# A change to a kernel

A Trainium2 kernel in Tile. Each change is traced through the code before it is run; then its result is given, and at the end why.

## The inputs

From the reference program:

~~~python
D_MODEL = 1024
BATCH = 1
SEQ = 256
DEPTH = 1
MIX_WIDTH = D_MODEL
HEAD_DIM = 64
SWA_Q_HEADS = 8
SWA_KV_HEADS = 2
SWA_GROUP = SWA_Q_HEADS // SWA_KV_HEADS
WINDOW = 128
BLOCK = 128
DIFF_HEADS = 4
DIFF_VDIM = 2 * HEAD_DIM
Q_BLOCK = 128
SWA_Q_COLS = SWA_Q_HEADS * HEAD_DIM
SWA_KV_COLS = SWA_KV_HEADS * HEAD_DIM
DIFF_QK_COLS = DIFF_HEADS * 2 * HEAD_DIM
DIFF_V_COLS = DIFF_HEADS * DIFF_VDIM
IN_COLS = SWA_Q_COLS + 2 * SWA_KV_COLS + 2 * DIFF_QK_COLS + DIFF_V_COLS
SWA_OUT = SWA_Q_HEADS * HEAD_DIM
DIFF_OUT = DIFF_HEADS * DIFF_VDIM
MEM_LEN = 256
CROSS_HEADS = 4
CROSS_HEAD_DIM = D_MODEL // CROSS_HEADS
D_FF = 4 * D_MODEL
ROPE_THETA = 10000.0
NORM_EPS = 1e-5
DEPTH_2 = 2
D_FF_2 = 2816
N_EVEN = (DEPTH_2 + 1) // 2
N_ODD = DEPTH_2 // 2
N_ADA = 9
EPS = 1e-6
NEG_INF = -1e30
CONV_WIDTH = 512
CONV_GROUPS = 8
CONV_TAPS = 3
MLA_HEADS = 8
MLA_NOPE = 64
MLA_ROPE = 32
MLA_V = 64
Q_LORA = 256
KV_LORA = 128
HY_IN = 3 * CONV_WIDTH + Q_LORA + KV_LORA + MLA_ROPE
def setup_inputs(seed=0):
    out = dict(first_inputs(seed))
    for name, value in second_inputs(seed + 1).items():
        if name != "x":
            out[name + "_2"] = value
    return out
def setup_inputs(seed=0):
    import zlib
    import numpy as np
    out = dict(_drawn_inputs(seed))
    spreads = {}
    factors = {'g_mix': 3.006,
     'sinks': 7.919,
     'lambda_q1': 3.711,
     'lambda_k2': 8.0,
     'g_diff': 4.324,
     'g_cross': 8.0,
     'g_mem': 8.0,
     'g_mlp': 3.185,
     'g_final': 2.747,
     'norm_g_2': 5.022,
     'final_g_2': 8.43,
     'hy_q_norm_2': 60.353,
     'hy_kv_norm_2': 64.0,
     'nsa_cmp_pe_2': 57.976,
     'nsa_gate_b_2': 64.0,
     'nsa_cmp_w1_2': 3.115}
    for name, (base, spread) in spreads.items():
        noise = np.random.default_rng([zlib.crc32(name.encode()), seed]).standard_normal(out[name].shape)
        drawn = base * np.exp(spread * noise) if base else spread * noise
        out[name] = __import__('jax').numpy.asarray(drawn.astype(out[name].dtype))
    for name, factor in factors.items():
        out[name] = (out[name] * factor).astype(out[name].dtype)
    return out
~~~

## The kernel

This version passes the check below. Parts that the changes do not touch are left out, as marked.

~~~python
import math
from collections import deque
from contextlib import ExitStack
import numpy as np
import concourse.bass as bass
import concourse.tile as tile
from concourse import mybir
import concourse._compat as _compat
def _warn_once_fixed(msg, *args, **kwargs):
    pass
_compat.warn_once_per_call_stack = _warn_once_fixed
_compat.log.warn_once_per_call_stack = _warn_once_fixed
F = mybir.dt.float32
R = mybir.dt.float32r
B16 = mybir.dt.bfloat16
I32 = mybir.dt.int32
AF = mybir.ActivationFunctionType
OP = mybir.AluOpType
AX = mybir.AxisListType
P = 128
S = 256
D = 1024
KD = D // P
# ... lines 24 to 28 left out
SPLIT_AHEAD = 3
LEAD = 2
def _tiles(w):
    K, M = w.shape
    return w.reshape(K // P, P, M // P, P).transpose(0, 2, 1, 3)
def _units(seq):
    T, _, n = seq.shape
# ... lines 36 to 39 left out
def pack_pairs(w):
    t = _tiles(w)
    K, M = t.shape[:2]
# ... lines 43 to 47 left out
def pack_rows(w, kk):
    K, M = w.shape
# ... lines 50 to 58 left out
def layout(i):
# ... lines 60 to 96 left out
    uq = g("hy_w_uq_2")[0].reshape(256, 8, 96)
    uq = np.concatenate([uq, np.zeros((256, 8, 32), np.float32)], 2).reshape(256, 8 * P)
    a["hy_uq"] = pack_pairs(uq)
    ukv = g("hy_w_ukv_2")[0].reshape(P, 8, P)
# ... lines 101 to 131 left out
def constants():
# ... lines 133 to 154 left out
    inv = np.zeros((P, 2), np.float32)
    inv[:, 0] = f64[p % 32]
    inv[64:96, 1] = f16[(r - 64) % 16]
    sgn = np.zeros((P, 2), np.float32)
    sgn[:, 0] = np.where(p % 64 < 32, -1.0, 1.0)
    sgn[64:96, 1] = np.where(r - 64 < 16, -1.0, 1.0)
    parts = [eye, perm64, permM, kz,
             np.where(ok, 0.0, NEG).reshape(P, 32), ok.reshape(P, 32), inv, sgn]
    join = lambda xs: np.ascontiguousarray(np.concatenate([x.astype(np.float32) for x in xs], 1))
    return join(parts), join([caus, prev, caus, vz.reshape(P, 512)])
class Slices:
    def __init__(self, sizes):
        self.at, o = {}, 0
        for n, s in sizes:
            self.at[n] = (o, o + s)
            o += s
        self.size = o
COLP = Slices([("c", 8), ("g_mix", 8), ("g_cross", 8), ("g_mem", 8), ("g_mlp", 8), ("g_final", 8),
               ("final_g", 8), ("norm_g", 48), ("ada_b", 144), ("conv", 12), ("q_norm", 2),
               ("kv_norm", 1), ("g_diff", 1), ("pe", 32), ("w2k", 128), ("w2v", 128)])
ROWP = Slices([("sinks", 8), ("lq1", 64), ("lk1", 64), ("lq2", 64), ("lk2", 64), ("gate_b", 48)])
# ... lines 176 to 183 stand in the diff
        if j >= len(b) or (i < len(a) and i * len(b) <= j * len(a)):
            out.append(a[i])
            i += 1
        else:
            out.append(b[j])
            j += 1
    return out
class Kernel:
    def __init__(self, tc, ctx, dram, out):
        self.tc, self.nc, self.dram, self.out = tc, tc.nc, dram, out
        pool = lambda n, b, **k: ctx.enter_context(tc.tile_pool(name=n, bufs=b, **k))
        self.const = pool("const", 1)
        self.work = pool("work", 2)
        self.gp = pool("gp", 64)
# ... lines 198 to 204 stand in the diff
        return self.work.tile(shape, dt, name=name, tag=tag or name, bufs=bufs)
    def t(self, name, shape=None, dt=F):
        return self.work.tile(shape or [P, S], dt, name=name, tag="t", bufs=9)
    def c(self, name, shape, dt=F):
# ... lines 209 to 214 stand in the diff
        self.flip ^= 1
        if self.flip:
# ... lines 217 to 219 left out
    def split(self, hi, lo, src):
        self.act(hi, src)
        self.nc.vector.tensor_tensor(lo, src, hi.bitcast(F), OP.subtract)
    def mm(self, out, lhsT, rhs, start=True, stop=True):
# ... lines 224 to 231 left out
    def stream_init(self, steps):
        entries, seen, nreg = [], None, 0
        for s in steps:
# ... lines 235 to 238 left out
            if s.sub is not None:
                entries[-1][3].append(s.sub)
        self.order = sorted(range(len(entries)), key=lambda e: entries[e][0])
        self.entries = entries
        self.live, self.raws, self.next_dma = 0, {}, 0
        self.subs = [(e, n, len(x[3])) for e, x in enumerate(entries) for n in range(len(x[3]))]
        self.next_split = 0
        self.parts = {}
    def issue(self, upto=RAW_BUFS):
        while self.live < upto and self.next_dma < len(self.order):
            e = self.order[self.next_dma]
            name, idx = self.entries[e][1]
            src = self.dram[name]
            n = src.shape[-1]
            t = self.rawp.tile([P, 2048], F, name="raw", tag="raw")
            self.nc.sync.dma_start(t[:, :n], src[idx])
# ... lines 255 to 262 stand in the diff
                assert self.next_split > must
                break
            a, b = self.entries[e][3][n]
            hi = self.hp.tile([P, 1024], R, name="whi", tag="whi")
            lo = self.hp.tile([P, 1024], R, name="wlo", tag="wlo")
            self.split(hi[:, :b - a], lo[:, :b - a], self.raws[e][:, a:b])
            self.parts[self.next_split] = (hi, lo)
            if n == cnt - 1:
                del self.raws[e]
                self.live -= 1
            self.next_split += 1
            self.issue()
# ... lines 275 to 293 left out
    def pairs(self, name, x, kc, evac, unit0=0, npairs=None):
        steps, state = [], {}
# ... lines 296 to 298 left out
            def fn(hi, lo, s0=s0):
                for t in range(s0, s0 + sub_tiles):
                    pr, r = divmod(t, 2 * kc)
                    k, m = divmod(r, 2)
                    if r == 0:
                        state["ps"] = self.ps("mm", [P, 2, S], "mm")
                    o = (t - s0) * P
                    xh, xl = x[0](k), x[1](k)
                    self.mm3(state["ps"][:, m, :], (hi[:, o:o + P], lo[:, o:o + P]), (xh, xl),
                             start=r == 0, stop=k == kc - 1)
                    if r == 2 * kc - 1:
                        evac(pr, state["ps"])
# ... lines 311 to 313 left out
    def singles(self, name, x, kc, evac, nm=8):
        steps, state = [], {}
        for s0 in range(0, nm * kc, 8):
            def fn(hi, lo, s0=s0):
                for t in range(s0, s0 + 8):
                    m, k = divmod(t, kc)
                    if k == 0:
                        state["ps"] = self.ps("mm", [P, S], "mm")
                    o = (t - s0) * P
                    self.mm3(state["ps"], (hi[:, o:o + P], lo[:, o:o + P]), (x[0](k), x[1](k)),
                             start=k == 0, stop=k == kc - 1)
                    if k == kc - 1:
                        evac(m, state["ps"])
# ... lines 327 to 329 left out
    def rowsteps(self, name, x, width, evac, unit0=0, nk=8, kk=4, sub_k=2):
        steps, state = [], {}
        for k0 in range(0, nk, sub_k):
            def fn(hi, lo, k0=k0):
                if k0 == 0:
                    state["ps"] = [self.ps("mm", [P, 512], "mm") for _ in range(2)]
                for k in range(k0, k0 + sub_k):
                    o = (k - k0) * width
                    for tb in range(2):
                        t = slice(tb * P, tb * P + P)
                        self.mm3(state["ps"][tb][:, :width], (hi[:, o:o + width], lo[:, o:o + width]),
                                 (x[0](k)[:, t], x[1](k)[:, t]), start=k == 0, stop=k == nk - 1, swap=True)
                if k0 + sub_k == nk:
                    for tb in range(2):
                        evac(tb, state["ps"][tb])
# ... lines 345 to 347 left out
    def norm_part(self, st, c, n, xc, gain):
# ... lines 349 to 371 left out
    def norm_sum(self, st, width, eps):
        nc = self.nc
        two = "two" in st
        ps = self.ps("ssum", [P, 4], "O", bufs=1)
# ... lines 376 to 388 left out
        def diag(rr):
            dg = self.t("dg")
            for tb in range(2):
                nc.vector.tensor_scalar(dg[:, tb * P:tb * P + P], self.eye, rr[:, tb:tb + 1], None, op0=OP.mult)
            return dg
        rr = inverse(ps[:, 0:2], eps, "rr")
        if two:
            v = self.w("v2", [P, 2])
            nc.vector.tensor_mul(v, rr, rr)
            nc.vector.tensor_tensor(v, ps[:, 2:4], v, OP.mult)
# ... lines 399 to 403 left out
            st["dg"] = diag(rr)
    def norm_bc(self, st):
# ... lines 406 to 415 stand in the diff
                                               op0=OP.mult, op1=OP.mult)
            else:
                nc.vector.tensor_tensor(t, st["xg"][c], st["rb"], OP.mult)
# ... lines 419 to 435 stand in the diff
            steps.append(Step(part))
        steps += self.take(fill[0])
        steps.append(Step(lambda: self.norm_sum(st, width, eps)))
        steps += self.take(fill[1])
        def f2():
            self.norm_bc(st)
            self.norm_apply(st, n, shift, dst)
            if table is not None:
                self.nc.scalar.preload_act_table(table)
            if after is not None:
# ... lines 446 to 448 left out
        steps += self.take(fill[2])
        return steps
    def h_alloc(self):
        hi = self.work.tile([P, KD, S], R, name="hhi", tag="hhi", bufs=1)
        lo = self.work.tile([P, KD, S], R, name="hlo", tag="hlo", bufs=1)
        self.h = (hi, lo)
    def h_dst(self):
        def dst(c):
            if c == 0:
                self.h_alloc()
            return self.h[0][:, c, :], self.h[1][:, c, :]
        return dst
    def h_src(self):
        return (lambda k: self.h[0][:, k, :], lambda k: self.h[1][:, k, :])
    def take(self, n):
        out = []
        while self.fill and (n > 0 or self.fill[0].unit is None):
            s = self.fill.popleft()
            out.append(s)
            if s.unit is not None:
                n -= 1
        return out
    def take_all(self, r):
        out = []
        while self.fill and self.fill[0].tag <= r:
            out.append(self.fill.popleft())
        return out
    def ada_steps(self, l):
        st = {}
        steps = []
        M = self.M[l]
        def unit(u):
            def fn(raw):
                if u == 0:
                    st["ps"] = self.ps("ada", [P, 512], "ada", bufs=1)
                for b in range(4):
                    if u < 32:
                        r, k, w = u // 8, u % 8, 512
                        self.mm(st["ps"][32 * b:32 * b + 32, :], self.Z[:, k, 31 - r:63 - r],
                                raw[:, b * 512:(b + 1) * 512], start=u == 0, stop=u == 31)
                        continue
                    for kk in range(2):
                        k = 2 * (u - 32) + kk
# ... lines 492 to 502 stand in the diff
                if r == 4:
                    for g in range(4):
# ... lines 505 to 514 left out
                for s in (2 * r, 2 * r + 1):
                    if s in (1, 4, 7):
                        self.nc.vector.scalar_tensor_tensor(
                            M[:, s, :], M[:, s, :], 1.0, self.norm_g[:, l, s // 3, :],
                            op0=OP.add, op1=OP.mult)
                    elif s in (2, 8):
                        self.nc.vector.tensor_scalar(M[:, s, :], M[:, s, :], 0.5, None, op0=OP.mult)
            return fn
        for u in range(36):
            s = Step(unit(u), (f"ada{l}", u), raw=True)
# ... lines 525 to 534 stand in the diff
        if mask == "caus":
            self.mm(ps[:, 0:3:2, :], self.identb, self.mask[:, 0:3:2, :], start=True, stop=False)
        else:
            self.mm(ps, self.identb, self.mask, start=True, stop=False)
        self.mm(ps[:, 0, :], q[:, :P], kz[:, :P], start=False, stop=True)
        self.mm(ps[:, 1:3, :], q[:, P:], kz, start=False, stop=True)
        return ps
    def softmax(self, ps, sink=None, factor=None):
        nc = self.nc
        nm = self.w("nm", [P, 2], bufs=4)
# ... lines 545 to 547 left out
        if sink is not None:
# ... lines 549 to 559 left out
        if factor is not None:
            nc.vector.tensor_tensor(r, r, factor, OP.mult)
        return p, r
    def scale_p(self, p, r):
        nc = self.nc
        nc.vector.tensor_scalar(p[:, 0, :], p[:, 0, :], r[:, 0:1], None, op0=OP.mult)
        nc.vector.tensor_scalar(p[:, 1:3, :], p[:, 1:3, :], r[:, 1:2], None, op0=OP.mult)
    def transp(self, p):
        ps = self.ps("pT", [P, 3, P], "T")
        for s in range(3):
            self.nc.tensor.transpose(ps[:, s, :], p[:, s, :], self.eye)
        t = self.w("pTs", [P, 3 * P], bufs=3)
        self.copy(t, ps.rearrange("p a b -> p (a b)"))
        return t
    def pv(self, o, v0, v1, pT, start=True, stop=True):
# ... lines 575 to 581 stand in the diff
            rot = self.ps("rot", [P, S], "S")
            self.mm(rot, perm, raw)
            t1 = self.t("rt1")
            nc.vector.scalar_tensor_tensor(t1, raw, scale, C, op0=OP.mult, op1=OP.mult)
            t2 = self.t("rt2")
            nc.vector.scalar_tensor_tensor(t2, rot, scale, Sn, op0=OP.mult, op1=OP.mult)
            for rows, dst in outs:
                nc.vector.tensor_add(dst[rows], t1[rows], t2[rows])
        return fin
    def split_out(self, ps, name, scale=None):
        hi, lo = self.g(name + "h", R), self.g(name + "l", R)
        if scale is None:
            self.split(hi, lo, ps)
        else:
            self.act(hi, ps, AF.Copy, scale=scale)
# ... lines 597 to 603 left out
    def load_consts(self):
# ... lines 605 to 616 left out
        k = lambda n: cst[:, CST.at[n][0]:CST.at[n][1]]
        self.eye, self.perm64, self.permM = k("eye"), k("perm64"), k("permM")
        self.kzm, self.cadd, self.cmul = k("kz"), k("cadd"), k("cmul")
        self.inv, self.sgn = k("inv"), k("sgn")
# ... lines 621 to 628 left out
            nc.vector.memset(t, e)
            self.eps[e] = t
# ... lines 631 to 638 stand in the diff
        self.mtmp = []
        for n, e in ((0, 384), (384, 640), (640, 896)):
            t = self.w("mtmp", [P, 384], tag="p", bufs=4)
            nc.sync.dma_start(t[:, :e - n], self.dram["cstb"][:, n:e])
            self.mtmp.append((t, n, e))
        self.issue(4)
        self.mem = [self.g(f"mem{c}") for c in range(KD)]
        for c in range(KD):
            nc.sync.dma_start(self.mem[c], self.dram["memT"][:, c, :])
        self.issue()
    def late_consts(self):
# ... lines 650 to 652 left out
        for t, n, e in self.mtmp:
            nc.gpsimd.tensor_copy(mvf[:, n:e], t[:, :e - n])
# ... lines 655 to 689 stand in the diff
        self.sinks = self.row("sinks")
        self.nsinks = self.c("nsinks", [P, 8])
        nc.vector.tensor_scalar(self.nsinks, self.sinks, -1.0, None, op0=OP.mult)
        d = self.w("lam", [P, 2], bufs=1)
        for n in range(2):
            t = self.w("lamt", [P, 64], bufs=1)
            nc.vector.tensor_mul(t, self.row(f"lq{n + 1}"), self.row(f"lk{n + 1}"))
            nc.vector.tensor_reduce(d[:, n:n + 1], t, AX.X, OP.add)
        self.act(d, d, AF.Exp)
        self.lam = self.c("lamc", [P, 1])
        nc.vector.tensor_sub(self.lam, d[:, 0:1], d[:, 1:2])
        nc.vector.tensor_scalar(self.lam, self.lam, 0.8 - 0.6, None, op0=OP.add)
    def first_block(self):
        nc = self.nc
        steps = [Step(self.load_consts)]
        st = {}
        xs = lambda c: self.x[:, c, :]
        gcol = lambda n: (lambda c: self.col(n)[:, c:c + 1])
# ... lines 708 to 726 stand in the diff
        C = lambda: self.tab[0]
# ... lines 728 to 737 left out
        def fin_in(pr):
            def fn():
# ... lines 740 to 750 left out
                for m in range(2):
# ... lines 752 to 757 left out
                    else:
                        hd = 2 * (pr - 5) + m
                        for n in range(2):
# ... lines 761 to 767 stand in the diff
            for n in range(2):
                self.copy(vd[tb][n], ps[:, n * S:(n + 1) * S])
# ... lines 770 to 780 stand in the diff
            def fn():
                j, kv = hd % 4, hd // 4
                ps = self.scores(qr[j], kz[kv], mask="swa")
                p, r = self.softmax(ps, sink=hd)
                self.scale_p(p, r)
                sw[hd] = p
            return Step(fn)
        def sT(hd):
            def fn():
                sw[hd] = self.transp(sw[hd])
            return Step(fn)
# ... lines 792 to 798 stand in the diff
                    o[j] = self.split_out(sw["o"], "o")
            return Step(fn)
        heads = [(j, kv) for j in range(4) for kv in range(2)]
        att = []
        for n in range(8 + 4):
            if n < 8:
                att.append(sS(heads[n][0] + 4 * heads[n][1]))
            if 2 <= n < 10:
                att.append(sT(heads[n - 2][0] + 4 * heads[n - 2][1]))
# ... lines 808 to 817 stand in the diff
            def fn():
                ab = []
                for n in range(2):
                    ps = self.scores(qd[hd], kd[hd, n])
                    ab.append(self.softmax(ps, factor=None if n == 0 else self.lam.to_broadcast([P, 2])))
                (p0, r0), (p1, r1) = ab
                self.scale_p(p1, r1)
                nc.vector.scalar_tensor_tensor(p0[:, 0, :], p0[:, 0, :], r0[:, 0:1], p1[:, 0, :],
                                               op0=OP.mult, op1=OP.subtract)
                nc.vector.scalar_tensor_tensor(p0[:, 1:3, :], p0[:, 1:3, :], r0[:, 1:2], p1[:, 1:3, :],
                                               op0=OP.mult, op1=OP.subtract)
                df[hd] = p0
            return Step(fn)
        def dT(hd):
            def fn():
                df[hd] = self.transp(df[hd])
# ... lines 834 to 852 left out
        def dR():
# ... lines 854 to 862 left out
        def dO(hd):
            def fn():
                tp = self.ps("odT", [P, 2, P], "T")
                od = dall["o"][hd]
                for tb in range(2):
                    nc.tensor.transpose(tp[:, tb, :], od[:, tb * P:tb * P + P], self.eye)
                o[4 + hd] = self.split_out(tp.rearrange("p a b -> p (a b)"), "o", scale=self.gd)
            return Step(fn)
        def gd():
            self.gd = self.c("gd", [P, 1])
            nc.vector.tensor_scalar(self.gd, self.col("g_diff"), 0.8, None, op0=OP.mult)
        datt = [Step(gd)]
        for n in range(4 + 2):
            if n < 4:
                datt.append(dS(n))
            if 1 <= n < 5:
# ... lines 879 to 885 stand in the diff
                ck[2 * pr + m] = self.g("ck")
                self.copy(ck[2 * pr + m], ps[:, m, :])
        def evac_cv(half):
            def fn(tb, ps):
                for n in range(2):
                    t = cv[tb, 2 * half + n] = self.g("cv")
                    self.copy(t, ps[:, n * S:(n + 1) * S])
            return fn
# ... lines 894 to 900 stand in the diff
                if gate is None:
                    nc.vector.tensor_add(xc, ps, xc)
                else:
                    nc.vector.scalar_tensor_tensor(xc, ps, gate(m), xc, op0=OP.mult, op1=OP.add)
                self.norm_part(st, m, KD, xc, gain)
            return evac
# ... lines 907 to 913 stand in the diff
                t = cq[2 * pr + m] = self.g("cq")
                self.act(t, ps[:, m, :], AF.Copy, scale=1.0 / 16)
        cqs = self.pairs("w_cq", h, KD, evac_cq, npairs=4)
        xa = {}
        def xS(hd, tb):
            def fn():
                ps = self.ps("sc", [P, S], "S")
                for n in range(2):
                    self.mm(ps, cq[2 * hd + n][:, tb * P:tb * P + P], ck[2 * hd + n], start=n == 0, stop=n == 1)
                nm = self.w("nm", [P, 2], bufs=4)
                nc.vector.tensor_reduce(nm[:, 0:1], ps, AX.X, OP.max, negate=True)
                p = self.w("p", [P, 3, P], bufs=4).rearrange("p a b -> p (a b)")
                sm = self.w("sm", [P, 2], bufs=4)
                self.act(p[:, :S], ps, AF.Exp, bias=nm[:, 0:1], accum_out=sm[:, 0:1])
                r = self.w("r", [P, 2], bufs=4)
                nc.vector.reciprocal(r[:, 0:1], sm[:, 0:1])
                nc.vector.tensor_scalar(p[:, :S], p[:, :S], r[:, 0:1], None, op0=OP.mult)
                xa[hd, tb] = p
            return Step(fn)
        def xT(hd):
            def fn():
                tp = self.ps("pT", [P, 2, S], "T")
                for tb in range(2):
                    p = xa.pop((hd, tb))
                    for n in range(2):
                        nc.tensor.transpose(tp[:, n, tb * P:tb * P + P], p[:, n * P:(n + 1) * P], self.eye)
                xa[hd] = [self.g("xpT"), self.g("xpT")]
                for n in range(2):
                    self.copy(xa[hd][n], tp[:, n, :])
            return Step(fn)
        def xP(hd):
# ... lines 945 to 951 stand in the diff
            return Step(fn)
        xatt = []
        for n in range(4 + 2):
            if n < 4:
                xatt += [xS(n, 0), xS(n, 1)]
            if 1 <= n < 5:
# ... lines 958 to 968 stand in the diff
                t = self.t("ft")
# ... lines 970 to 976 left out
        mlp = self.pairs("w_up", h, KD, evac_up, npairs=16)
        M = self.M[0]
        def two():
            st["two"] = gcol("g_final")
# ... lines 981 to 988 stand in the diff
        def keep_x():
            rb = self.ps("rb1", [P, S], "S")
            self.mm(rb, self.ones, st["dg1"])
            for c in range(KD):
                nc.vector.scalar_tensor_tensor(xs(c), xs(c), self.col("g_final")[:, c:c + 1], rb,
# ... lines 994 to 1000 stand in the diff
        xs = lambda c: self.x[:, c, :]
        first = (l, f) == (0, 0)
        steps = self.norm_steps(st, KD, D, 1e-5 if first else 1e-6, lambda c: M[:, s0, c:c + 1], self.h_dst(),
                                fill=fill, table=AF.Silu, after=self.keep_x if first else None)
        nxt = {(0, 0): lambda c: self.M[0][:, 4, c:c + 1], (0, 1): lambda c: self.M[1][:, 1, c:c + 1],
               (1, 0): lambda c: self.M[1][:, 4, c:c + 1], (1, 1): lambda c: self.col("final_g")[:, c:c + 1]}[l, f]
        gg = self.gg
        def evac(pr, ps):
            s = self.t("ft")
            self.act(s, ps[:, 0, :], AF.Silu)
            nc.vector.tensor_mul(s, ps[:, 1, :], s)
# ... lines 1012 to 1018 stand in the diff
        st, nc = self.st, self.nc
        M = self.M[0]
        xs = lambda c: self.x[:, c, :]
        steps = self.norm_steps(st, KD, D, 1e-6, lambda c: M[:, 3, c:c + 1], self.h_dst(), fill=(1, 1, 2),
                                table=AF.Exp)
        h = self.h_src()
# ... lines 1025 to 1027 left out
        tab = lambda: self.tab[1]
        def evac_z(pr, ps):
            for m in range(2):
# ... lines 1031 to 1041 left out
                else:
# ... lines 1043 to 1050 left out
                    else:
# ... lines 1052 to 1055 left out
                        for j in (1, 2):
                            nc.vector.scalar_tensor_tensor(a, vp[:, j:j + S], cw(j), a, op0=OP.mult, op1=OP.add)
                        nc.vector.tensor_mul(a, src, a)
                        hi, lo = self.g("yh", R), self.g("yl", R)
                        self.split(hi, lo, a)
                        y[c] = (hi, lo)
        zs = self.pairs("hy_in", h, KD, evac_z, npairs=8)
        def kr_fin():
# ... lines 1064 to 1068 left out
        def kdst(c):
            ckvn[c] = (self.g("ckh", R), self.g("ckl", R))
# ... lines 1071 to 1078 stand in the diff
                pend[2 * pr + m] = self.rope(ps[:, m, :], *tab(), self.permM, scale)
        def fin_q(pr):
            def fn():
# ... lines 1082 to 1088 stand in the diff
                self.act(t[0:64], ps[0:64, m, :])
                nc.vector.tensor_copy(t[64:P], z["kr"][64:P])
        qsrc = (lambda k: cqn[k][0], lambda k: cqn[k][1])
        ksrc = (lambda k: ckvn[k][0], lambda k: ckvn[k][1])
        ukv = self.pairs("hy_ukv", ksrc, 1, evac_k, npairs=4)
        def fn_v(hi, lo):
            for tb in range(2):
                ps = self.ps("mm", [P, 512], "mm")
                t = slice(tb * P, tb * P + P)
                self.mm3(ps, (hi[:, :512], lo[:, :512]), (ksrc[0](0)[:, t], ksrc[1](0)[:, t]), True, True, swap=True)
                v[tb] = [self.g("v"), self.g("v")]
                for n in range(2):
# ... lines 1101 to 1107 stand in the diff
                ps = self.scores(q[hd], kz[hd])
                p, r = self.softmax(ps)
                self.scale_p(p, r)
                sw[hd] = p
            return Step(fn)
        def mT(hd):
            def fn():
                sw[hd] = self.transp(sw[hd])
            return Step(fn)
        def mP(hd):
# ... lines 1118 to 1124 stand in the diff
                    y[4 + hd // 2] = self.split_out(sw["o"], "o")
            return Step(fn)
        for n in range(8 + 4):
            if n < 8:
                at.append(mS(n))
            if 2 <= n < 10:
# ... lines 1131 to 1137 stand in the diff
    def uq_steps(self, qsrc, evac_q, fin_q):
        ss = self.pairs("hy_uq", qsrc, 2, evac_q, npairs=4)
        out = []
        for n, s in enumerate(ss):
# ... lines 1142 to 1144 left out
    def nsa(self):
        st, nc = self.st, self.nc
        M = self.M[1]
        xs = lambda c: self.x[:, c, :]
        steps = self.norm_steps(st, KD, D, 1e-6, lambda c: M[:, 3, c:c + 1], self.h_dst(), fill=(1, 1, 2),
                                table=AF.Silu)
        h = self.h_src()
# ... lines 1152 to 1172 left out
        ins = self.pairs("nsa_in", h, KD, evac_in, npairs=6)
# ... lines 1174 to 1185 left out
        vs = self.rowsteps("nsa_v", h, 304, evac_v)
        def cmp1(m):
# ... lines 1188 to 1203 left out
        def cmp2(m):
# ... lines 1205 to 1262 left out
            def fn():
                s = cmp.pop(("p", half))
                tp = self.ps("cT", [P, 2, P], "T")
                for tb in range(2):
                    nc.tensor.transpose(tp[:, tb, :], s[:, tb].rearrange("p j n -> p (j n)"), self.eye)
                t = cmp["pT", half] = self.g("cpT")
                self.copy(t, tp.rearrange("p a b -> p (a b)"))
            return Step(fn)
        sw = {}
        def nS(j, g, b):
            def fn():
                ps = self.scores(q[j], kz[b, g])
                gv = gate["g"].rearrange("p t (h b) -> p t h b", b=3)
                p, r = self.softmax(ps, factor=gv[:, :, 8 * g + j, 1 + b])
                self.scale_p(p, r)
                sw[j, g, b] = p
            return Step(fn)
        def nT(j, g, b):
            def fn():
                sw[j, g, b] = self.transp(sw[j, g, b])
            return Step(fn)
# ... lines 1284 to 1290 stand in the diff
                if g == 1 and b == 1:
                    o[j] = self.split_out(sw["o"], "o")
            return Step(fn)
        items = [(j, g, b) for j in range(8) for b in range(2) for g in range(2)]
        att = []
        for n in range(len(items) + 4):
            if n == len(items) // 2:
                half = len(att)
            if n < len(items):
                att.append(nS(*items[n]))
            if 2 <= n < len(items) + 2:
                att.append(nT(*items[n - 2]))
            if n in (1, 17):
                att.append(cS(n // 17))
            if n in (3, 19):
# ... lines 1306 to 1314 stand in the diff
        return steps
    def finish(self):
        st, nc = self.st, self.nc
        steps = [Step(lambda: self.norm_sum(st, D, 1e-6))]
        def fn():
            self.norm_bc(st)
            for c in range(0, KD, 2):
                for n in (c, c + 1):
                    nc.vector.tensor_tensor(self.x[:, n, :], st["xg"][n], st["rb"], OP.mult)
                nc.sync.dma_start(self.out[:, c:c + 2, :], self.x[:, c:c + 2, :])
        steps.append(Step(fn))
        return steps
    def build(self):
        self.M = [LazyM(self, 0), LazyM(self, 1)]
        self.fill = deque()
        for l in range(2):
            self.fill.extend(self.ada_steps(l))
# ... lines 1332 to 1339 stand in the diff
        steps += self.finish()
        self.run(postpone(steps))
def postpone(steps):
    out, held = [], []
    for s in steps:
        if s.late:
            held.append([s.late, s])
            continue
        out.append(s)
        for h in held:
            h[0] -= 1.0 if s.sub is not None else 0.0 if s.raw else 0.34
        out += [h[1] for h in held if h[0] <= 0]
        held = [h for h in held if h[0] > 0]
    return out + [h[1] for h in held]
class LazyM:
    def __init__(self, k, l):
        self.k, self.l, self.have = k, l, set()
# ... lines 1357 to 1364 left out
def kernel(**inputs):
# ... lines 1366 to 1369 left out
    dram = {}
    for n, a in arrays.items():
        dram[n] = nc.dram_tensor(n, a.shape, mybir.dt.from_np(a.dtype), kind="ExternalInput").ap()
# ... lines 1373 to 1378 left out
~~~

## The check

Each version is built for the chip and then run in the instruction-level simulator with its race detector on. The run must end, and the outputs must be finite and agree with the reference within bounds. A version can fail by a data race, a semaphore race, a deadlock, NaN or inf, wrong values, a read of memory that it has not written, or a refusal by the build. The simulator fills memory that was never written with NaN and refuses most reads of bytes that still belong to an earlier tile. Tile gives a tile its slot at its first write; tiles of one tag take their slots in the order in which the code first writes them, while other ready work may be reordered; a deadlock over slots is found when the kernel is built.

## Change 1, to the kernel above

~~~diff
--- before.py
+++ after.py
@@ -176,8 +176,8 @@
 CST = Slices([("eye", 128), ("perm64", 128), ("permM", 128), ("kz", 32),
               ("cadd", 32), ("cmul", 32), ("inv", 2), ("sgn", 2)])
 class Step:
-    def __init__(self, fn, unit=None, sub=None, raw=False):
-        self.fn, self.unit, self.sub, self.raw, self.late = fn, unit, sub, raw, 0
+    def __init__(self, fn, unit=None, sub=None, raw=False, late=0):
+        self.fn, self.unit, self.sub, self.raw, self.late = fn, unit, sub, raw, late
 def merge(a, b):
     out, i, j = [], 0, 0
     while i < len(a) or j < len(b):
@@ -198,7 +198,7 @@
         self.rawp = pool("rawp", RAW_BUFS)
         self.hp = pool("hp", SPLIT_BUFS)
         self.psum = pool("psum", 2, space=bass.MemoryType.PSUM)
-        self.flip = 0
+        self.flip = self.oflip = 0
     def g(self, name, dt=F, shape=None):
         return self.gp.tile(shape or [P, S], dt, name=name, tag="g")
     def w(self, name, shape, dt=F, tag=None, bufs=2):
@@ -209,6 +209,11 @@
         return self.const.tile(shape, dt, name=name, tag=name)
     def ps(self, name, shape, tag, bufs=2, dt=F):
         return self.psum.tile(shape, dt, name=name, tag=tag, bufs=bufs)
+    def otile(self, other=False):
+        self.oflip ^= 1
+        if other and self.oflip:
+            return self.ps("o", [P, S], "mm")
+        return self.ps("o", [P, S], "O", bufs=1)
     def act(self, out, in_, func=AF.Copy, **k):
         return self.nc.scalar.activation(out, in_, func, **k)
     def copy(self, out, in_):
@@ -255,8 +260,8 @@
             self.raws[e] = t
             self.next_dma += 1
             self.live += 1
-    def pump(self, must):
-        while self.next_split <= must + SPLIT_AHEAD and self.next_split < len(self.subs):
+    def pump(self, must, ahead=SPLIT_AHEAD):
+        while self.next_split <= must + ahead and self.next_split < len(self.subs):
             e, n, cnt = self.subs[self.next_split]
             self.issue()
             if e not in self.raws:
@@ -406,10 +411,10 @@
         rb = self.ps("rb", [P, S], "S")
         self.mm(rb, self.ones, st["dg"])
         st["rb"] = rb
-    def norm_apply(self, st, n, shift, dst):
+    def norm_apply(self, st, n, shift, dst, c0=0, c1=None):
         nc = self.nc
-        lo_of = []
-        for c in range(n):
+        last = None
+        for c in range(c0, c1 or n):
             t = self.t("nt")
             if "two" in st:
                 nc.vector.scalar_tensor_tensor(t, self.x[:, c, :], st["gain"](c), st["rb"],
@@ -419,17 +424,16 @@
             hi, lo = dst(c)
             if shift is None:
                 self.act(hi, t)
-                lo_of.append((nc.vector.tensor_tensor, (lo, t, hi.bitcast(F), OP.subtract), {}))
+                nxt = (nc.vector.tensor_tensor, (lo, t, hi.bitcast(F), OP.subtract), {})
             else:
                 sh = shift(c)
                 self.act(hi, t, AF.Identity, bias=sh)
-                lo_of.append((nc.vector.scalar_tensor_tensor, (lo, t, sh, hi.bitcast(F)),
-                              dict(op0=OP.add, op1=OP.subtract)))
-            if c:
-                f, a, k = lo_of[c - 1]
-                f(*a, **k)
-        f, a, k = lo_of[-1]
-        f(*a, **k)
+                nxt = (nc.vector.scalar_tensor_tensor, (lo, t, sh, hi.bitcast(F)),
+                       dict(op0=OP.add, op1=OP.subtract))
+            if last:
+                last[0](*last[1], **last[2])
+            last = nxt
+        last[0](*last[1], **last[2])
     def norm_steps(self, st, n, width, eps, shift, dst, fill=(1, 1, 1), part=None, table=None, after=None):
         steps = []
         if part:
@@ -492,11 +496,15 @@
                         self.mm(st["ps"][32 * b:32 * b + 32, :256], self.Z[:, k, 27:59],
                                 raw[:, kk * 1024 + b * 256:kk * 1024 + (b + 1) * 256], start=False, stop=u == 35)
             return fn
+        def keep(r):
+            def fn():
+                st["sb"] = self.w("adasb", [P, 512], tag="big", bufs=1)
+                self.act(st["sb"], st["ps"])
+            return fn
         def post(r):
             def fn():
                 M.have.update((2 * r, 2 * r + 1))
-                sb = self.w("adasb", [P, 512], tag="big", bufs=1)
-                self.act(sb, st["ps"])
+                sb = st["sb"]
                 tp = self.ps("adat", [P, 4, P], "T")
                 for c in range(4):
                     self.nc.tensor.transpose(tp[:, c, :], sb[:, c * P:(c + 1) * P], self.eye)
@@ -525,10 +533,11 @@
             s.tag = 10 * l + min(u // 8, 4)
             steps.append(s)
             if u % 8 == 7 or u == 35:
-                s = Step(post(min(u // 8, 4)))
-                s.tag = 10 * l + min(u // 8, 4)
-                s.late = 2
-                steps.append(s)
+                r = min(u // 8, 4)
+                for f, late in ((keep, 0.9), (post, 2.5)):
+                    s = Step(f(r), late=late)
+                    s.tag = 10 * l + r
+                    steps.append(s)
         return steps
     def scores(self, q, kz, tag="S", mask="caus"):
         ps = self.ps("sc", [P, 3, P], tag)
@@ -575,7 +584,7 @@
         self.mm(o, v0, pT[:, :S], start=start, stop=False)
         self.mm(o[:, P:], v1, pT[:, S:], start=False, stop=stop)
     def rope(self, ps, C, Sn, perm, scale):
-        raw = self.t("ra")
+        raw = self.g("ra")
         self.act(raw, ps)
         def fin(outs):
             nc = self.nc
@@ -631,8 +640,9 @@
     def late_loads(self):
         nc = self.nc
         rowp = self.c("rowp", [P, ROWP.size])
-        self.posi = self.w("posi", [P, 2, S], I32, tag="big", bufs=1)
-        nc.sync.dma_start(self.posi, self.dram["pos"])
+        self.posi = [self.g("posi", I32) for _ in range(2)]
+        for n in range(2):
+            nc.sync.dma_start(self.posi[n], self.dram["pos"][:, n, :])
         nc.sync.dma_start(rowp, self.dram["rowp"])
         self.row = lambda n: rowp[:, ROWP.at[n][0]:ROWP.at[n][1]]
         self.issue(2)
@@ -655,35 +665,37 @@
         self.mask, self.vzm = mv[:, 0:3, :], mv[:, 3:7, :]
         self.identb = self.c("identb", [P, P], B16)
         nc.gpsimd.tensor_copy(self.identb, self.eye)
-    def rope_tables(self):
+    def rope_tables(self, n):
         nc = self.nc
-        self.tab = []
         two_pi = 2 * math.pi
         c1 = 6.28125
         c2 = float(np.float32(np.round((two_pi - c1) * 2 ** 20) / 2 ** 20))
         c3 = float(np.float32(two_pi - c1 - c2))
         magic = 1.5 * 2 ** 23
         pi = float(np.nextafter(np.float32(math.pi), np.float32(0)))
-        hpi = self.c("hpi", [P, 1])
-        nc.vector.memset(hpi, math.pi / 2)
-        for n in range(2):
-            pos = self.t("posf")
-            nc.vector.tensor_copy(pos, self.posi[:, n, :])
-            ang = self.t("rt1")
-            nc.vector.tensor_scalar(ang, pos, self.inv[:, n:n + 1], None, op0=OP.mult)
-            kf = self.t("rt2")
-            nc.vector.tensor_scalar(kf, ang, 1.0 / two_pi, magic, op0=OP.mult, op1=OP.add)
-            nc.vector.tensor_scalar(kf, kf, magic, None, op0=OP.subtract)
-            for cc in (c1, c2, c3):
-                nc.vector.scalar_tensor_tensor(ang, kf, -cc, ang, op0=OP.mult, op1=OP.add)
-            nc.vector.tensor_scalar(ang, ang, pi, -pi, op0=OP.min, op1=OP.max)
-            sn = self.c(f"sin{n}", [P, S])
-            cs = self.c(f"cos{n}", [P, S])
-            self.act(sn, ang, AF.Sin)
-            self.act(kf, ang, AF.Abs)
-            self.act(cs, kf, AF.Sin, scale=-1.0, bias=hpi)
-            nc.vector.tensor_scalar(sn, sn, self.sgn[:, n:n + 1], None, op0=OP.mult)
-            self.tab.append((cs, sn))
+        if n == 0:
+            self.tab = []
+            self.hpi = self.c("hpi", [P, 1])
+            nc.vector.memset(self.hpi, math.pi / 2)
+        pos = self.t("posf")
+        nc.vector.tensor_copy(pos, self.posi[n])
+        ang = self.t("rt1")
+        nc.vector.tensor_scalar(ang, pos, self.inv[:, n:n + 1], None, op0=OP.mult)
+        kf = self.t("rt2")
+        nc.vector.tensor_scalar(kf, ang, 1.0 / two_pi, magic, op0=OP.mult, op1=OP.add)
+        nc.vector.tensor_scalar(kf, kf, magic, None, op0=OP.subtract)
+        for cc in (c1, c2, c3):
+            nc.vector.scalar_tensor_tensor(ang, kf, -cc, ang, op0=OP.mult, op1=OP.add)
+        nc.vector.tensor_scalar(ang, ang, pi, -pi, op0=OP.min, op1=OP.max)
+        sn = self.c(f"sin{n}", [P, S])
+        cs = self.c(f"cos{n}", [P, S])
+        self.act(sn, ang, AF.Sin)
+        self.act(kf, ang, AF.Abs)
+        self.act(cs, kf, AF.Sin, scale=-1.0, bias=self.hpi)
+        nc.vector.tensor_scalar(sn, sn, self.sgn[:, n:n + 1], None, op0=OP.mult)
+        self.tab.append((cs, sn))
+        if n:
+            return
         self.Z = self.c("Z", [P, 8, 63])
         nc.gpsimd.memset(self.Z, 0.0)
         self.act(self.Z[:, :, 31], self.col("c"), AF.Silu)
@@ -708,19 +720,22 @@
         def first_part():
             for c in range(KD):
                 self.norm_part(st, c, KD, xs(c), gcol("g_mix"))
+            self.pump(0, 0)
         steps += self.norm_steps(st, KD, D, 1e-5, None, self.h_dst(), fill=(0, 0, 0), part=first_part)
-        steps.append(Step(self.late_consts))
-        steps.append(Step(self.rope_tables))
         h = self.h_src()
         hm = {}
         def mdst(c):
             hm[c] = (self.g(f"hmh{c}", R), self.g(f"hml{c}", R))
             return hm[c]
         stm = {}
-        def mem_part():
-            for c in range(KD):
-                self.norm_part(stm, c, KD, self.mem[c], gcol("g_mem"))
-        msteps = self.norm_steps(stm, KD, D, 1e-5, None, mdst, fill=(0, 0, 0), part=mem_part, table=AF.Exp)
+        mparts = [Step(lambda c=c: self.norm_part(stm, c, KD, self.mem[c], gcol("g_mem"))) for c in range(KD)]
+        msum = Step(lambda: self.norm_sum(stm, D, 1e-5))
+        def mapply(c0):
+            def fn():
+                if c0 == 0:
+                    self.norm_bc(stm)
+                self.norm_apply(stm, KD, None, mdst, c0, c0 + 4)
+            return Step(fn)
         hms = (lambda k: hm[k][0], lambda k: hm[k][1])
         qr, kz, va, qd, kd, vd = {}, {}, {}, {}, {}, {}
         pend = {}
@@ -761,7 +776,7 @@
                             kd[hd, n] = self.zeroed("kd", n)
                         outs = [(slice(0, 64), kd[hd, 0]), (slice(64, P), kd[hd, 1])]
                     pend.pop((pr, m))(outs)
-            return Step(fn)
+            return Step(fn, late=1.3)
         ins = self.pairs("w_in", h, KD, evac_in, npairs=7)
         def evac_v(tb, ps):
             vd[tb] = [self.g("vd"), self.g("vd")]
@@ -770,11 +785,9 @@
         vsteps = self.rowsteps("w_in_v", h, 512, evac_v)
         seq = []
         for pr in range(7):
-            seq += ins[2 * pr:2 * pr + 1]
-            if pr:
-                seq.append(fin_in(pr - 1))
-            seq += ins[2 * pr + 1:2 * pr + 2]
-        seq += vsteps[:1] + [fin_in(6)] + vsteps[1:]
+            seq += ins[2 * pr:2 * pr + 2] + [fin_in(pr)]
+        seq += vsteps
+        seq[1:1] = [Step(lambda: self.rope_tables(0)), Step(self.late_consts)]
         o = {}
         sw = {}
         def sS(hd):
@@ -792,7 +805,7 @@
         def sP(hd, j, kv):
             def fn():
                 if kv == 0:
-                    sw["o"] = self.ps("o", [P, S], "O", bufs=1)
+                    sw["o"] = self.otile()
                 v = lambda tb: va[0][:, tb * P + 64 * kv:tb * P + 64 * kv + 64]
                 self.pv(sw["o"][64 * kv:64 * kv + 64, :], v(0), v(1), sw.pop(hd))
                 if kv == 1:
@@ -808,10 +821,12 @@
             if 4 <= n:
                 j, kv = heads[n - 4]
                 att.append(sP(j + 4 * kv, j, kv))
-        cut = 3 * 3
-        steps += seq[:cut]
-        steps += msteps
-        steps += merge(seq[cut:], att)
+        subs = [n for n, x in enumerate(seq) if x.sub is not None]
+        c1, c2, c3 = subs[4], subs[8], subs[10]
+        steps += seq[:c1] + merge(seq[c1:c2], mparts)
+        steps += seq[c2:c2 + 1] + [msum] + seq[c2 + 1:c3 + 1] + [mapply(0), mapply(4)]
+        steps += [Step(lambda: self.nc.scalar.preload_act_table(AF.Exp))]
+        steps += merge(seq[c3 + 1:], att)
         df = {}
         dall = {}
         def dS(hd):
@@ -879,7 +894,7 @@
                 datt.append(dT(n - 1))
             if 2 <= n:
                 datt.append(dP(n - 2))
-        datt += [Step(dR)] + [dO(n) for n in range(4)]
+        dend = [Step(dR)] + [dO(n) for n in range(4)]
         ck, cv = {}, {}
         def evac_ck(pr, ps):
             for m in range(2):
@@ -894,7 +909,7 @@
         csteps = self.pairs("w_ck", hms, KD, evac_ck, npairs=4)
         for half in range(2):
             csteps += self.rowsteps("w_cv", hms, 512, evac_cv(half), unit0=2 * half)
-        steps += merge(csteps, datt)
+        steps += merge(merge(csteps[:12], datt), self.take(6)) + merge(csteps[12:], dend)
         def residual(st, gate, gain):
             def evac(m, ps):
                 xc = self.x[:, m, :]
@@ -907,7 +922,7 @@
         self.residual = residual
         osrc = (lambda k: o[k][0], lambda k: o[k][1])
         steps += self.singles("w_out", osrc, KD, residual(st, None, gcol("g_cross")))
-        steps += self.norm_steps(st, KD, D, 1e-5, None, self.h_dst(), fill=(1, 1, 2), table=AF.Exp)
+        steps += self.norm_steps(st, KD, D, 1e-5, None, self.h_dst(), fill=(1, 1, 1), table=AF.Exp)
         cq = {}
         def evac_cq(pr, ps):
             for m in range(2):
@@ -945,7 +960,7 @@
             def fn():
                 t = xa.pop(hd)
                 for dc in range(2):
-                    ps = self.ps("o", [P, S], "O", bufs=1)
+                    ps = self.otile(True)
                     for n in range(2):
                         self.mm(ps, cv[n, hd][:, dc * P:dc * P + P], t[n], start=n == 0, stop=n == 1)
                     o[2 * hd + dc] = self.split_out(ps, "o")
@@ -958,11 +973,11 @@
                 xatt += [xT(n - 1)]
             if 2 <= n:
                 xatt += [xP(n - 2)]
-        steps += cqs[:4]
+        steps += cqs[:2] + [Step(lambda: self.rope_tables(1))] + cqs[2:4]
         steps += merge(cqs[4:], xatt[:2])
-        steps += merge(xatt[2:], self.take(8))
+        steps += merge(xatt[2:], self.take(4))
         steps += self.singles("w_co", osrc, KD, residual(st, None, gcol("g_mlp")))
-        steps += self.norm_steps(st, KD, D, 1e-5, None, self.h_dst(), fill=(1, 1, 2))
+        steps += self.norm_steps(st, KD, D, 1e-5, None, self.h_dst(), fill=(1, 1, 1))
         gg = {}
         def evac_up(pr, ps):
             for m in range(2):
@@ -981,8 +996,7 @@
             g2 = self.c("g2", [P, KD])
             nc.vector.tensor_mul(g2, self.col("g_final"), M[:, 1, :])
             st["gain"] = lambda c: g2[:, c:c + 1]
-        rest = self.take_all(4)
-        steps += merge(mlp, rest)
+        steps += merge(mlp, self.take(8))
         steps.append(Step(two))
         steps += self.singles("w_down", gsrc, 32, residual(st, None, None))
         self.st = st
@@ -994,7 +1008,7 @@
                                                op0=OP.mult, op1=OP.mult)
         self.keep_x = keep_x
         return steps
-    def ff(self, l, f, fill):
+    def ff(self, l, f, fill, spread=0):
         st, nc = self.st, self.nc
         M = self.M[l]
         s0 = 0 if f == 0 else 6
@@ -1012,7 +1026,7 @@
             gh, gl = self.g("gh", R), self.g("gl", R)
             self.split(gh, gl, s)
             gg[pr] = (gh, gl)
-        steps += self.pairs(f"w13_{l}{f}", self.h_src(), KD, evac, npairs=22)
+        steps += merge(self.pairs(f"w13_{l}{f}", self.h_src(), KD, evac, npairs=22), self.take(spread))
         steps += self.singles(f"w2_{l}{f}", self.gsrc, 22, self.residual(st, lambda m: M[:, s0 + 2, m:m + 1], nxt))
         return steps
     def hybrid(self):
@@ -1071,8 +1085,7 @@
             return ckvn[c]
         nq = self.norm_steps(stq, 2, 256, 1e-6, None, qdst, fill=(0, 0, 0))
         nk = self.norm_steps(stk, 1, 128, 1e-6, None, kdst, fill=(0, 0, 0), table=AF.Exp)
-        steps += zs[:4]
-        steps += zs[4:5] + [nq[0], nk[0], Step(kr_fin)] + zs[5:6] + [nq[1], nk[1]] + self.take(2)
+        steps += zs[:5] + [nq[0], nk[0]] + zs[5:7] + [nq[1], nk[1], Step(kr_fin)]
         scale = 96 ** -0.5
         def evac_q(pr, ps):
             for m in range(2):
@@ -1082,7 +1095,7 @@
                 for m in range(2):
                     t = q[2 * pr + m] = self.g("q")
                     pend.pop(2 * pr + m)([(slice(0, P), t)])
-            return Step(fn)
+            return Step(fn, late=0.9)
         def evac_k(pr, ps):
             for m in range(2):
                 t = kz[2 * pr + m] = self.g("k")
@@ -1101,7 +1114,7 @@
                     self.copy(v[tb][n], ps[:, n * S:(n + 1) * S])
         ukv.append(Step(fn_v, ("hy_ukv", 0), (1024, 1536)))
         uq = self.uq_steps(qsrc, evac_q, fin_q)
-        steps += zs[6:7] + ukv[:1] + zs[7:8] + ukv[1:] + uq
+        steps += zs[7:8] + uq + ukv + zs[8:9]
         at, sw = [], {}
         def mS(hd):
             def fn():
@@ -1118,7 +1131,7 @@
             def fn():
                 e = hd % 2
                 if e == 0:
-                    sw["o"] = self.ps("o", [P, S], "O", bufs=1)
+                    sw["o"] = self.otile()
                 vv = lambda tb: v[tb][hd // 4][:, (hd % 4) * 64:(hd % 4) * 64 + 64]
                 self.pv(sw["o"][64 * e:64 * e + 64, :], vv(0), vv(1), sw.pop(hd))
                 if e == 1:
@@ -1131,7 +1144,7 @@
                 at.append(mT(n - 2))
             if 4 <= n:
                 at.append(mP(n - 4))
-        steps += merge(at, merge(zs[8:], self.take(6)))
+        steps += merge(at, merge(zs[9:], self.take(4)))
         ysrc = (lambda k: y[k][0], lambda k: y[k][1])
         steps += self.singles("hy_out", ysrc, KD, self.residual(st, lambda m: M[:, 5, m:m + 1], lambda c: M[:, 7, c:c + 1]))
         return steps
@@ -1284,7 +1297,7 @@
         def nP(j, g, b):
             def fn():
                 if g == 0 and b == 0:
-                    ps = sw["o"] = self.ps("o", [P, S], "O", bufs=1)
+                    ps = sw["o"] = self.otile(True)
                     self.mm(ps, cmp["v"][j % 4 // 2][:, j % 2, :], cmp["pT", j // 4], start=True, stop=False)
                 v = lambda tb: vt[tb][:, b * P + 64 * g:b * P + 64 * g + 64]
                 self.pv(sw["o"][64 * g:64 * g + 64, :], v(0), v(1), sw.pop((j, g, b)), start=False, stop=b == 1)
@@ -1306,9 +1319,9 @@
                 att.append(cT(n // 17))
             if 4 <= n:
                 att.append(nP(*items[n - 4]))
-        steps += ins[:2] + [cmp1(0), cmp1(1)] + ins[2:4] + [cmp2(0), cmp2(1)] + vs
-        steps += [Step(lambda: nc.scalar.preload_act_table(AF.Exp))]
-        steps += ins[4:8]
+        steps += ins[:5] + [cmp1(0)] + ins[5:6] + vs[:1] + [cmp1(1)] + vs[1:2] + [cmp2(0)] + vs[2:3] + [cmp2(1)]
+        steps += [Step(lambda: nc.scalar.preload_act_table(AF.Exp))] + vs[3:]
+        steps += ins[6:8]
         steps += merge(ins[8:12], att[:half]) + merge(att[half:], self.take_all(13))
         osrc = (lambda k: o[k][0], lambda k: o[k][1])
         steps += self.singles("nsa_out", osrc, KD, self.residual(st, lambda m: M[:, 5, m:m + 1], lambda c: M[:, 7, c:c + 1]))
@@ -1332,8 +1345,8 @@
         steps = self.first_block()
         steps += self.ff(0, 0, (1, 1, 2))
         steps += self.hybrid()
-        steps += self.ff(0, 1, (1, 1, 2))
-        steps += self.ff(1, 0, (1, 1, 2))
+        steps += self.ff(0, 1, (1, 1, 2), 8)
+        steps += self.ff(1, 0, (1, 1, 2), 8)
         steps += self.nsa()
         steps += self.ff(1, 1, (1, 1, 2))
         assert not self.fill
~~~

### Trace

1. Hunks in order.
   - `Step` gains `late`; `oflip` added.
   - `otile` picks PSUM tag "O" or "mm".
   - `pump` gains `ahead`.
   - `norm_apply` takes a chunk range `c0, c1`.
   - ada `post` is split into `keep` (PSUM to `adasb`, tag "big") at late 0.9 and `post` at 2.5.
   - rope `raw` moves from tag "t" to tag "g"; `posi` becomes two "g" tiles.
   - `rope_tables(n)` is split in two.
   - The first block is reordered: memory norm in pieces, `fin_in` late 1.3, `dend` apart.
   - Ada takes are redistributed (6, 3, 4, 3, 8, then `spread`).
   - Hybrid and NSA step orders change.

2. `norm_apply`. With c = 0..3 then 4..7, `last` starts as None per call. c=0 stores `nxt`; c=1 emits the lo of 0; the tail emits the lo of 3. The second call covers 4..7. With c1 None, `c1 or n` gives n. `rb` is made only when c0 == 0 and stays in `stm`. All 8 chunks of hi and lo are written once.

3. Ada counts. Are all 72 units taken, and is each `M` column ready?
   - First block: 6+3+4+3+8 = 24, so layer 0 r=0..2. `two` needs M[0][1], r=0, reached at unit 8.
   - ff(0,0): 28. It needs columns 0, 2 and 4, all within r ≤ 2.
   - Hybrid: norm to 32 (r=3, for column 7), then 4 more to 36 (r=4).
   - ff(0,1): 40, spread to 48. Gain M[1][1] needs 44.
   - ff(1,0): 52, spread to 60. Gate column 2 needs 52; gain column 4 needs 60.
   - NSA: 64, then `take_all(13)` to 68 (r=3, column 7).
   - ff(1,1): 72. The assert holds.

   One case to check is ff(1,0): 44 w13 subs merged with 8 units plus keep and post, 10 items. The last item (j=9) is placed when i*10 > 396, at i=40, so four subs follow and 2.5 runs out before w2's first evac.

4. Can keep(r+1) overtake post(r), so that post reads another `st["sb"]`? Units of row r use `self.Z[:, k, 31 - r:63 - r]`, which puts the one nonzero column at r; other rows gain zero. `start` is only at u == 0. A later copy therefore still holds row r, and overtaking would not spoil it. The layer change matters more, since tag "ada" has bufs=1: layer 1 unit 0 comes in ff(0,1)'s norm, after the 8 `hy_out` subs, by which time keep 0.9 and post 2.5 of layer 0 have run.

5. `keep` reads PSUM in mid-accumulation while later units write it. The Trainium skill's PSUM page allows a synchronised read of a partial sum and warns of bank collisions between engines; Tile orders both accesses as they touch one tile. Every 32-row slice b=0..3 is written at 512 columns by u=0, so all of [P,512] is written before the copy.

6. `otile`. Tags mm 2, S 2, T 2, O 1, ada 1 make 8 banks, unchanged. Does "mm" hold more than two open tiles in code order? In `xP` the cqs pairs are closed, so o opens alone. In `nP` the merge with ins[8:12] leaves one pair tile and at most one o open: two. `ssum` in "O" occurs with no o open. In the hybrid `otile()` uses "O" only; zs[8] opens one mm tile and zs[9] closes it, with no other mm user between them in the printed lines.

7. NSA order: `vs[:1]` opens two mm tiles, closed at vs[3]; cmp1(1), cmp2(0) and cmp2(1) fall between. The bodies of cmp1 and cmp2 are left out, so their PSUM tag is unknown. If it were "mm", their first write would need a slot that only vs's evacuation frees. vs does not depend on cmp by data in printed lines. Some risk stays open here.

8. Tag "g", 64 slots.
   - In late projection, after the last read of mem: hm 16, qr 4, kz 2, va up to 2, qd 4, kd 8, vd 4, o up to 8, posi 1, ra about 4, so about 53.
   - In the diff phase: hm 16, qd, kd and vd 16, o 8, od 4, ck 8, cv 4, posi 1, so 57.
   - In the MLP, gg takes 16 pairs × 2 × 2 = 64, exactly full on the assumption that `evac_up` puts both halves in "g". The second `posi` is last read in `rope_tables(1)`, placed after cqs[:2], well before. Its slot is free by then, so no slot cycle arises.

9. `rope_tables(0)` now precedes `late_consts`. It reads `self.posi[0]`, `self.row`, `self.inv` and `self.col`, none of them made in the printed lines of `late_consts`. `posi` is written by `late_loads`, whose call is left out; its weight issues and mem loads belong before the first weight use. `self.tab` is appended for n=0 after seq[0]; pair 0 evacuates on the second sub, after it. Tab[1] is appended in the cq phase, before the hybrid. `if n: return` keeps Z, sinks and lam single. The `mtmp` tiles (3 of 4 "p" slots) are read in `late_consts` before any softmax.

10. `pump(0, 0)` in `first_part`: must=0 and next_split=0, and `issue` runs first. The first sub's entry is issued among the earliest, so the assert branch is not met. One hi/lo pair is split, and the later default pump continues from 1.

11. Late steps. `fin_in(6)` at 1.3 follows sub 13; the steps up to sub 14 of vsteps release it, before datt. The pr 2 fin (qr[2], qr[3]) is released by sub 7, before att begins after sub 10. `fin_q` at 0.9 follows uq[1] and is released after the first ukv sub, before `mS`. `pend` entries hold `ra` in "g", so a delayed fin no longer pins tag "t". `kr_fin` runs before `evac_k` reads `z["kr"]`.

12. Stream units: two subs of 1024 make one raw load. csteps cut at 12 is even; ins[4] and ins[5] are adjacent; zs[8] and zs[9] have only unit-less steps between them; the ukv steps are now contiguous. Raw units interleave as in the former mlp merge.

13. Weighing: no certain fault was met. The riskiest new access is `post` reading `st["sb"]` after a separate `keep`, closed by the row selection of `self.Z[:, k, 31 - r:63 - r]` and the release counts. The hidden cmp1/cmp2 tags and the "g" total leave a small chance of a slot deadlock. The forecast is a pass.

Verdict before the run: it passes the check (chance of passing: 79 in 100).

### Result

The version passed the check.

## Why change 1 passed

A near version deadlocked:

~~~text
DeadlockException: Deadlock detected!
Tile raw_8179 (needed by I-8180, InstDMACopy from kernel.py::259) is waiting for a slot of tag 'raw' (without tag= or offset=, a tile's tag is its name) of pool 'rawp' (bufs=5); all of that tag's slots are held by raw_7730, raw_7804, raw_7882, raw_7968, raw_8069.
Tile rt1_8146 (needed by I-8147, InstTensorScalarPtr from kernel.py::594) is waiting for a slot of tag 't' of pool 'work' (bufs=9); all of that tag's slots are held by cu_8063, ra_8084, ra_8086, ra_8101, ra_8103, ra_8122, ra_8124, ra_8139, ra_8141.
[cut]
~~~

From that version to this one:

~~~diff
--- before.py
+++ after.py
@@ -585,5 +585,5 @@
         self.mm(o[:, P:], v1, pT[:, S:], start=False, stop=stop)
     def rope(self, ps, C, Sn, perm, scale):
-        raw = self.t("ra")
+        raw = self.g("ra")
         self.act(raw, ps)
         def fin(outs):
~~~

The tightest place is the delayed rope tail. With `return Step(fn, late=0.9)`, `fin_q` runs later than its evacuation, while each `evac_q` call starts two ropes. Each rope's `raw` stays live until `fin` has used it in `self.mm(rot, perm, raw)` and in the `t1` product.

The near version drew `raw` from `self.t("ra")`, tag "t", `bufs=9`. Its message lists the holders: eight `ra` tiles, two for each of four pairs, plus `cu_8063`; that is all nine. `rt1_8146` is the first tile of tag "t" that its `fin` needs (`rot`, before it, is in PSUM), and `rt1` must be written before any `ra` can be freed. The rule, from the message and the stated slot behaviour, is that a waiting tile gets a slot only when a holder is released. The full raw pool in the message is likely a consequence. `cu` belongs to unprinted code, likely the hybrid convolution, and why it stays held is not visible.

`raw = self.g("ra")` puts those eight tiles in the 64-slot "g" pool, so they no longer fill "t" and `rt1` finds a slot. The build's refusal gives no program, so nothing reaches a chip.

The trace in hindsight. The forecast was right. Step 11 decided it: "a delayed fin no longer pins tag "t"" names the real protection, but it never counted the eight pending `ra` against nine slots. Step 8 summed "g" only for projection, diff and MLP; the hybrid phase, where four pairs wait, was not summed. Step 12 is false as worded: it calls ins[4] and ins[5] adjacent, but the printed `ins[:5] + [cmp1(0)] + ins[5:6]` puts `cmp1(0)` between them, which the pass shows to be harmless. Step 11's "follows uq[1] and is released after the first ukv sub" is likely wrong for the first `fin_q`: in the message's numbering `rt1_8146` comes only five after `ra_8141`, too soon for a ukv sub between them, so that `fin` was released right after uq[1]; the body of `uq_steps` is left out. Step 8's full 64 rests on the left-out `evac_up`, and step 9 on the unprinted call of `late_loads`. The pass settles step 7's doubt over the cmp1 and cmp2 tags and step 13's over the "g" total, as far as a slot deadlock in this build goes.

To carry over. When a consumer step is postponed, count every tile live in its tag at the latest release point, those it keeps live and those held by others, and add the first tile the consumer itself must obtain from that tag.
